# A change to a kernel

A Trainium2 kernel in Tile for eight cores. Each change is traced through the code before it is run; then its result is given, and at the end why.

## The inputs

From the reference program:

~~~python
D_MODEL = 2048
BATCH = 1
SEQ = 256
DEPTH = 1
GRID_W = 64
CTX_LEN = 256
D_FF = 5632
N_MOD = 9
RET_HEADS = 8
RET_DK = 64
RET_DV = 128
RET_CHUNK = 128
RET_ROPE_BASE = 10000.0
MLA_HEADS = 8
MLA_Q_RANK = 512
MLA_KV_RANK = 256
MLA_NOPE = 128
MLA_ROPE = 64
MLA_V = 128
AXIAL_BASE = 10000.0
Q_BLOCK = 128
RMS_EPS = 1e-6
GN_EPS = 1e-5
MIX_OUT = RET_HEADS * RET_DV + MLA_HEADS * MLA_V
SPLITS = (RET_HEADS * RET_DK, RET_HEADS * RET_DK, RET_HEADS * RET_DV, RET_HEADS * RET_DV,
          MLA_Q_RANK, MLA_KV_RANK, MLA_ROPE)
MIX_IN = sum(SPLITS)
kernel_name = "hymba_retention_mla_macaron_dit"
_drawn_inputs = setup_float32
def setup_float32(seed: int = 0) -> dict:
    key = jax.random.key(0)
    ks = jax.random.split(key, 24)
    f32 = jnp.float32
    def nrm(k, shape, scale):
        return jax.random.normal(k, shape, f32) * scale
    gam = 1.0 - 2.0 ** (-5.0 - jnp.arange(RET_HEADS, dtype=f32))
    decay_logit = jnp.log(gam) - jnp.log1p(-gam)
    return {
        "x": nrm(ks[0], (BATCH, SEQ, D_MODEL), 1.0),
        "c": nrm(ks[1], (BATCH, D_MODEL), 1.0),
        "ctx": nrm(ks[2], (BATCH, CTX_LEN, D_MODEL), 1.0),
        "c_ctx": nrm(ks[3], (D_MODEL,), 1.0),
        "ada_w": nrm(ks[4], (DEPTH, D_MODEL, N_MOD * D_MODEL), 0.5 * D_MODEL ** -0.5),
        "ada_b": nrm(ks[5], (DEPTH, N_MOD * D_MODEL), 0.02),
        "norm1_g": 1.0 + nrm(ks[6], (DEPTH, D_MODEL), 0.02),
        "ffn1_w_in": nrm(ks[7], (DEPTH, D_MODEL, 2 * D_FF), D_MODEL ** -0.5),
        "ffn1_w_out": nrm(ks[8], (DEPTH, D_FF, D_MODEL), D_FF ** -0.5),
        "norm2_g": 1.0 + nrm(ks[9], (DEPTH, D_MODEL), 0.02),
        "mix_w_in": nrm(ks[10], (DEPTH, D_MODEL, MIX_IN), D_MODEL ** -0.5),
        "ret_decay_fwd": decay_logit[None, :] + nrm(ks[11], (DEPTH, RET_HEADS), 0.05),
        "ret_decay_bwd": decay_logit[None, :] + nrm(ks[12], (DEPTH, RET_HEADS), 0.05),
        "mla_q_norm_g": 1.0 + nrm(ks[13], (DEPTH, MLA_Q_RANK), 0.02),
        "mla_w_uq": nrm(ks[14], (DEPTH, MLA_Q_RANK, MLA_HEADS * (MLA_NOPE + MLA_ROPE)), MLA_Q_RANK ** -0.5),
        "mla_kv_norm_g": 1.0 + nrm(ks[15], (DEPTH, MLA_KV_RANK), 0.02),
        "mla_w_ukv": nrm(ks[16], (DEPTH, MLA_KV_RANK, MLA_HEADS * (MLA_NOPE + MLA_V)), MLA_KV_RANK ** -0.5),
        "mix_w_out": nrm(ks[17], (DEPTH, MIX_OUT, D_MODEL), MIX_OUT ** -0.5),
        "norm3_g": 1.0 + nrm(ks[18], (DEPTH, D_MODEL), 0.02),
        "ffn2_w_in": nrm(ks[19], (DEPTH, D_MODEL, 2 * D_FF), D_MODEL ** -0.5),
        "ffn2_w_out": nrm(ks[20], (DEPTH, D_FF, D_MODEL), D_FF ** -0.5),
        "final_norm_g": 1.0 + nrm(ks[21], (D_MODEL,), 0.02),
    }
def setup_float32(seed=0):
    import zlib
    import numpy as np
    out = dict(_drawn_inputs(seed))
    spreads = {}
    factors = {'ada_b': 2.892,
     'norm1_g': 8.0,
     'norm2_g': 8.0,
     'mla_q_norm_g': 8.0,
     'mla_w_uq': 2.944,
     'mla_kv_norm_g': 8.0,
     'norm3_g': 23.654,
     'final_norm_g': 7.788}
    for name, (base, spread) in spreads.items():
        noise = np.random.default_rng([zlib.crc32(name.encode()), seed]).standard_normal(out[name].shape)
        drawn = base * np.exp(spread * noise) if base else spread * noise
        out[name] = __import__('jax').numpy.asarray(drawn.astype(out[name].dtype))
    for name, factor in factors.items():
        out[name] = (out[name] * factor).astype(out[name].dtype)
    return out
def setup_inputs():
    return {k: jnp.asarray(v).astype(jnp.bfloat16) for k, v in setup_float32(0).items()}
~~~

## The kernel

This version passes the check below. Parts that the changes do not touch are left out, as marked.

~~~python
import math
import numpy as np
from concourse import mybir
import concourse.bass as bass
BF = mybir.dt.bfloat16
HF = mybir.dt.float16
F32 = mybir.dt.float32
F32R = mybir.dt.float32r
AF = mybir.ActivationFunctionType
OP = mybir.AluOpType
AX = mybir.AxisListType
ALL8 = ("core_a", "core_b", "hbm")
RG = [list(range(8))]
P = 128
D = 2048
FS = 704
EPS = 1e-6
GN_EPS = 1e-5
DEPTH = 4.4
MLA_SCALE = 192.0 ** -0.5
def input_shard_spec():
    return {
# ... lines 23 to 38 left out
C_COSR, C_SINR, C_TABQ, C_TABKC, C_TABKS = 0, 512, 1024, 1280, 1536
C_ROT, C_E, C_ER = 1792, 1856, 2112
C_END = 2368
def _const_table():
# ... lines 43 to 64 left out
    for hh in range(2):
        for uu in range(32):
            for o in (0, 64):
                for b in (32, 96):
                    t[b + uu, C_E + 128 * hh + o + 32 * hh + uu] = 1.0
                    t[b + uu, C_ER + 128 * hh + o + 32 * hh + (uu + 16) % 32] = 1.0
    return t.astype(np.float16)
def kernel(tc, ins, outs):
    nc = tc.nc
    out = outs[0]
    sy, ve, sc_, gp, te = nc.sync, nc.vector, nc.scalar, nc.gpsimd, nc.tensor
    ET = mybir.EngineType
    import contextlib
    es = contextlib.ExitStack()
    with es:
        pool = es.enter_context(tc.sbuf_pool(name="sbuf", bufs=1))
        pp = es.enter_context(tc.psum_pool(name="ps", bufs=1))
        es.enter_context(tc.manual_schedule(engines={ET.PE, ET.SP, ET.Pool, ET.DVE, ET.Activation}))
        def st(shape, dt, name, tag=None, bufs=None):
            kw = {}
            if tag:
                kw["tag"] = tag
            if bufs:
                kw["bufs"] = bufs
            return pool.tile(shape, dt, name=name, **kw)
        def bank(name, dt=F32, n=512):
            return pp.tile([P, n], dt, name=name, tag="b", bufs=8)
        mm_last = [None]
        def mm(o, l, r, start, stop):
            mm_last[0] = te.matmul(o, l, r, start=start, stop=stop, skip_group_check=True)
        dep_info = mybir.DependencyInfo(mybir.DependencyClass.Sync, mybir.DependencyReason.DATA)
        def gate(inst, dep):
            tc.add_manual_dep(inst.ins, dep.ins.name, dep_info, reason="queue order")
            return inst
        queued = []
        def ld(dst, src, cost, dep=None):
            d = sy.dma_start(out=dst, in_=src)
            total = (queued[-1][1] if queued else 0.0) + cost
            old = [q for q in queued if q[1] <= total - DEPTH]
            if old:
                gate(d, old[-1][0])
            if dep is not None:
                gate(d, dep)
            queued.append((d, total))
            return d
        cvec = st([P, 2, 16], BF, "cvec")
        sc_.dma_start(out=cvec[:, 0, :], in_=ins["c"][0].rearrange("(p k) -> p k", p=P))
        sc_.dma_start(out=cvec[:, 1, :], in_=ins["c_ctx"].rearrange("(p k) -> p k", p=P))
        xin = st([P, 4, 256], BF, "xin")
        sc_.dma_start(out=xin[:, 0:2, :], in_=ins["x"][0].rearrange("(t p) d -> p t d", p=P))
# ... lines 115 to 118 left out
        sc_.dma_start(out=rows[18:20, :], in_=ins["norm1_g"][0].rearrange("(h p) -> h p", p=P))
# ... lines 120 to 122 left out
        def load_ada(j, dep=None):
            tiles = []
            for hk in range(2):
                t = st([P, 8, 256], BF, f"ada{j}_{hk}", tag="ada", bufs=4)
                ld(t[:], aw[:, 8 * hk:8 * hk + 8, bass.ds(pid * 256 + D * j, 256)], 1.59, None if hk else dep)
                tiles.append(t)
            return tiles
        def load_ada_half(t, j, hk, dep=None):
            ld(t[:, 8 * hk:8 * hk + 8], aw[:, 8 * hk:8 * hk + 8, bass.ds(pid * 256 + D * j, 256)], 1.59, dep)
            return t[:, 8 * hk:8 * hk + 8]
        def load_win(wt, name, ks, dep=None):
            w = ins[name][0].rearrange("(k p) (g c) -> p k g c", p=P, g=2)
            for n, k in enumerate(ks):
                ld(wt[:, k], w[:, k, :, bass.ds(pid * FS, FS)], 1.09, dep if n == 0 else None)
        def load_wout(name, dep):
            wo = st([P, 8, 5, 256], BF, name + "_t", tag="wout")
            wh = st([P, 4, 256], BF, name + "_h", tag="wouth")
            w = ins[name][0].rearrange("(r f) c -> r f c", f=FS)
            for r in range(8):
                ld(wo[:, r], w[r, 0:640].rearrange("(i p) c -> p i c", p=P), 0.99, None if r else dep)
            w2 = ins[name][0].rearrange("(q e f) c -> e f q c", e=2, f=FS)
            for e in range(2):
                ld(wh[64 * e:64 * e + 64], w2[e, 640:704], 0.4)
            return wo, wh
        ada = {1: load_ada(1)}
        ab = ins["ada_b"][0].rearrange("(j d) -> j d", d=D)
# ... lines 149 to 156 left out
        gp.iota(di[:], pattern=[[-128, 2], [1, 256]], base=0, channel_multiplier=-1,
                allow_small_or_imprecise_dtypes=True)
        ve.tensor_copy(ident[:], identf[:])
        identr = st([P, P], F32R, "identr")
# ... lines 161 to 173 left out
        def bcast(cc, sem, dst, src, pat="R p f -> S p R f"):
            return cc.remote_dma_broadcast_einops(dst, src, remote_sem=sem, repeat=pat)
        def send_a2a(cc, sem, dst, src):
            inc = cc.remote_dma_broadcast_einops(dst, src, remote_sem=sem, rearrange="R p S f -> S p R f")
            cc.wait_inc(sem, inc, acquire=[dst])
        def send(cc, sem, dst, src, pat="R p f -> S p R f"):
            inc = bcast(cc, sem, dst, src, pat)
            cc.wait_inc(sem, inc, acquire=[dst])
        def rsqrt(dst, src, n):
            gp.tensor_tensor(dst, src, mhalf[:, 0:n], OP.pow)
        def rsqrt_sum(rcv, n, name):
            tot = st([P, n], F32, name + "t", tag="rst", bufs=3)
            r = st([P, n], F32R, name, tag="rs", bufs=6)
            ve.tensor_reduce(tot[:], rcv.rearrange("p r n -> p n r"), AX.X, OP.add)
            rsqrt(r[:], tot[:], n)
            return r
        def row_bcast(cols_, name):
            b = bank(name)
            for i in range(cols_.shape[1]):
                mm(b[:, 128 * i:128 * i + 128], cols_[:, i:i + 1].broadcast_to([P, P]), identr[:], i == 0, True)
            return b
        def warm(n, name):
            b = bank("warm" + name)
            for i in range(n):
                mm(b[:, 0:256], ident[:], xT[:, 0, 0:256], i == 0, i == n - 1)
# ... lines 199 to 204 left out
        rcl = st([P, 2, 8, 256], HF, "rcl", tag="rcl")
        psl = st([P, 2, 8, 256], HF, "psl", tag="psl")
# ... lines 207 to 210 left out
        ccA = blkA.__enter__()
        cc = ccA
        if True:
# ... lines 214 to 223 left out
            def x_T(seg):
                for t in range(2 * seg, 2 * seg + 2):
                    for j in range(2):
                        te.transpose(px[:, 512 * j + 128 * t:512 * j + 128 * t + 128], xin[:, t, 128 * j:128 * j + 128], ident[:])
                ve.tensor_copy(xT[:, :, 256 * seg:256 * seg + 256],
                               px[:].rearrange("p (j f) -> p j f", j=2)[:, :, 256 * seg:256 * seg + 256])
# ... lines 230 to 235 left out
            ve.tensor_scalar(colp[:], cols[:, 0:18], 1.0, None, OP.add)
            def gemv(j, now=True, hs=(0, 1), g=None):
                g = g or bank(f"g{j}")
                for h in hs:
                    for k in range(16):
                        mm(g[:, 2 * h:2 * h + 2], ada[j][k // 8][:, k % 8, 128 * h:128 * h + 128], scc[:, k, :],
                           h == 0 and k == 0, k == 15)
                if now:
                    gemv_out(j, g)
                return g
            def gemv_out(j, g):
                for h in range(2):
                    c = 9 * h + j
                    src = g[h][:, 0:2] if isinstance(g, list) else g[:, 2 * h:2 * h + 2]
                    dst = mod[:, j, h, :]
                    if j in (1, 4, 7):
                        gcol = 18 + 2 * (j // 3) + h
                        ve.tensor_scalar(dst, src, colp[:, c:c + 1], cols[:, gcol:gcol + 1], OP.add, OP.mult)
                    elif j in (2, 8):
                        ve.tensor_scalar(dst, src, cols[:, c:c + 1], 32.0 if j == 2 else 0.5, OP.add, OP.mult)
                    else:
                        ve.tensor_scalar(dst, src, cols[:, c:c + 1], None, OP.add)
# ... lines 258 to 262 left out
            def scale_x(seg):
                for j in range(2):
                    ve.scalar_tensor_tensor(tmps[seg][:, j, :], xT[:, j, 256 * seg:256 * seg + 256],
                                            mod[:, 1, j, seg:seg + 1], rbx[seg][:, 0:256], OP.mult, OP.mult)
            scale_x(0)
            gz = [bank("g00"), bank("g01")]
            for kh in range(2):
                for h in range(2):
                    for k in range(8):
                        mm(gz[h][:, 0:2], ada[0][kh][:, k, 128 * h:128 * h + 128], scc[:, 8 * kh + k, :],
                           kh == 0 and k == 0, kh == 1 and k == 7)
            ve.tensor_scalar(tmps[0][:, 0, :], tmps[0][:, 0, :], cols[:, 0:1], None, OP.add)
            sc_.activation(tmps[0][:, 1, :], tmps[0][:, 1, :], AF.Identity, bias=cols[:, 9:10])
# ... lines 276 to 280 left out
            g0c = st([P, 1], F32, "g0c")
            ve.tensor_copy(g0c[:], gz[1][:, 0:1])
            sc_.activation(hss[0][:, 1, :], tmps[0][:, 1, :], AF.Identity, bias=g0c[:])
            KS = [0, 2, 4, 6, 8, 10, 12, 14, 1, 3, 5, 7, 9, 11, 13, 15]
            load_win(win1, "ffn1_w_in", KS[2:3], hs0)
            gate(gp.memset(cell[:], 0.0), queued[-1][0])
            send(cc, sm[2], hlv[2], hss[0][:, 1, :])
            load_win(win1, "ffn1_w_in", KS[3:4])
            sy.dma_start(out=xin[:, 2:4, :], in_=ins["ctx"][0].rearrange("(t p) d -> p t d", p=P))
            for t in range(2, 4):
                sc_.activation(sqd[:, 1, :], xin[:, t, :], AF.Square, accum_out=ssx[:, t:t + 1], scale=D ** -0.5)
            ve.tensor_scalar(ssx[:, 2:4], ssx[:, 2:4], EPS / 8, None, OP.add)
            send(cc, sm[6], ssB[:], ssx[:, 2:4])
            rxc = rsqrt_sum(ssB[:], 2, "rxc")
            def ctx_in():
                rbx.append(row_bcast(rxc[:], "rbx1"))
                scale_x(1)
                sc_.activation(hss[1][:, 0, :], tmps[1][:, 0, :], AF.Identity, bias=mod[:, 0, 0, 1:2])
                ve.tensor_scalar(hss[1][:, 1, :], tmps[1][:, 1, :], mod[:, 0, 1, 1:2], None, OP.add)
            warm(9, "a")
            load_win(win1, "ffn1_w_in", KS[4:8])
            for i, nm in enumerate(["norm2_g", "norm3_g"]):
                sy.dma_start(out=rows2[2 * i:2 * i + 2, :], in_=ins[nm][0].rearrange("(h p) -> h p", p=P))
            sy.dma_start(out=rows2[4:6, :], in_=ins["final_norm_g"].rearrange("(h p) -> h p", p=P))
            load_win(win1, "ffn1_w_in", KS[8:12])
            sy.dma_start(out=rows2[6:7, 64:128], in_=ins["mla_q_norm_g"][0:1, :])
            sy.dma_start(out=rows2[7:8, 64:96], in_=ins["mla_kv_norm_g"][0:1, :])
            sy.dma_start(out=lgx[:, 0:1], in_=ins["ret_decay_fwd"][0:1, 0:1].broadcast_to([P, 1]))
            sy.dma_start(out=lgx[:, 1:2], in_=ins["ret_decay_bwd"][0:1, 0:1].broadcast_to([P, 1]))
            load_win(win1, "ffn1_w_in", KS[12:16])
            wout1 = st([P, 5, 2048], BF, "wout1_t", tag="wout")
            wouth1 = st([P, 1024], BF, "wout1_h", tag="wouth")
            w1o = ins["ffn1_w_out"][0]
            for e in range(2):
                ld(wouth1[64 * e:64 * e + 64, :], w1o[640:704, 1024 * e:1024 * e + 1024], 0.4)
            for q in range(2):
                for i in range(5):
                    quarter = lambda ap: ap.rearrange("p (h q c) -> p h q c", h=2, q=2)[:, :, q, :]
                    wl = ld(quarter(wout1[:, i, :]), quarter(w1o[128 * i:128 * i + 128, :]), 0.8)
                    if (q, i) == (1, 0):
                        h1c_after = wl
            ada[2] = load_ada(2)
            ada[3] = load_ada(3)
            ada[4] = load_ada(4)
            dum = st([P, 2], F32, "dum")
            def preload(func):
                sc_.activation(dum[:, 0:1], mhalf[:, 0:1], func)
            a_l = st([P, 6, 256], HF, "a_l", tag="as")
            a_c = st([P, 6, 256], HF, "a_c", tag="as")
            dec = st([P, 4, 256], BF, "dec")
            def decay():
                lgf = st([P, 2], F32, "lgf")
                ta = st([P, 2], F32, "ta")
                tb = st([P, 2], F32, "tb")
                ve.tensor_scalar(tb[:], lgx[:], -1.0, None, OP.mult)
                ve.tensor_tensor(ta[:], lgx[:], tb[:], OP.max)
                sc_.activation(ta[:], ta[:], AF.Exp, scale=-1.0)
                sc_.activation(ta[:], ta[:], AF.Ln, bias=1.0)
                ve.tensor_scalar(tb[:], lgx[:], 0.0, None, OP.min)
                ve.tensor_tensor(lgf[:], tb[:], ta[:], OP.subtract)
                nlgb = st([P, 1], F32, "nlgb")
                ve.tensor_scalar(nlgb[:], lgf[:, 1:2], -1.0, None, OP.mult)
                lg256 = st([P, 2], F32, "lg256")
                ve.tensor_scalar(lg256[:], lgf[:], 256.0, None, OP.mult)
                t1 = st([P, 2, 256], F32, "t1b", tag="t1")
                t2 = st([P, 2, 256], F32, "t2b", tag="t2")
                ve.tensor_scalar(t1[:], di[:], 0.0, lgf[:, 0:1], OP.max, OP.mult)
                ve.tensor_scalar(t2[:], di[:], 0.0, nlgb[:, 0:1], OP.min, OP.mult)
                ve.tensor_tensor(t1[:], t1[:], t2[:], OP.add)
                sc_.activation(dec[:, 0:2, :], t1[:], AF.Exp)
                e1 = st([P, 2, 256], F32, "e1", tag="t1")
                e2 = st([P, 2, 256], F32, "e2", tag="t2")
                sc_.activation(e1[:], di[:], AF.Exp, scale=lgf[:, 0:1], bias=lg256[:, 0:1])
                sc_.activation(e2[:], di[:], AF.Exp, scale=nlgb[:, 0:1], bias=lg256[:, 1:2])
                ve.tensor_tensor(dec[:, 2:4, :], e1[:], e2[:], OP.add)
                preload(AF.Silu)
            wh = st([P, 16, 128], BF, "wh")
            def ffn_pairs(wt, h, a, nm, kouter, ascale, hooks={}):
                def evac(i, b):
                    sg = st([P, 256], F32, f"sg{nm}{i}", tag="sg", bufs=2)
                    if i < 5:
                        sc_.activation(sg[:], b[:, 0:256], AF.Silu)
                        ve.scalar_tensor_tensor(a[:, i, :], b[:, 256:512], ascale, sg[:], OP.mult, OP.mult)
                    else:
                        sc_.activation(sg[64:128, :], b[0:64, 0:256], AF.Silu)
                        for e in range(2):
                            ve.scalar_tensor_tensor(a[64 * e:64 * e + 64, 5, :], b[64:128, 0:256], ascale, sg[64:128, :], OP.mult, OP.mult)
                def pair(i, b, k, first, last, cs=(0, 1)):
                    for c0, rhs in [h(k)[c] for c in cs if c < len(h(k))]:
                        c1 = c0 + rhs.shape[-1]
                        st_ = first and c0 == 0
                        if i < 5:
                            mm(b[:, c0:c1], wt[:, k, 0, 128 * i:128 * i + 128], rhs, st_, last)
                            mm(b[:, 256 + c0:256 + c1], wt[:, k, 1, 128 * i:128 * i + 128], rhs, False, last)
                        else:
                            mm(b[:, c0:c1], wh[:, KS.index(k), :], rhs, st_, last)
                if kouter:
                    bs = [bank(f"A{nm}{i}") for i in range(6)]
                    half = lambda n: ve.tensor_copy(wh[:, n, :].rearrange("p (g c) -> p g c", g=2), wt[:, KS[n], :, 640:704])
                    for n, k in enumerate(KS):
                        for cs in ((0,), (1,)) if n == 0 else ((0, 1),):
                            for i in range(5):
                                pair(i, bs[i], k, n == 0, n == 15, cs)
                        half(n)
                        if n in hooks:
                            hooks[n]()
                    for n, k in enumerate(KS):
                        pair(5, bs[5], k, n == 0, n == 15)
                    for i in range(6):
                        evac(i, bs[i])
                else:
                    for i in range(6):
                        b = bank(f"A{nm}{i}")
                        for n, k in enumerate(KS):
                            pair(i, b, k, n == 0, n == 15)
                        evac(i, b)
                        if i in hooks:
                            hooks[i]()
            ffn_pairs(win1, lambda k: [(0, hlv[2][:, k // 2, :])] if k % 2 else [(128 * c, hlv[c][:, k // 2, :]) for c in range(2)], a_l, "l", True, 2.0 ** -6, {6: lambda: x_T(1), 8: lambda: (ctx_in(), decay())})
            gate(gp.memset(cell[:], 0.0), h1c_after)
            send(cc, sm[3], hc[:], hss[1][:].rearrange("p j f -> p (j f)"))
            def late_cols():
                cps2 = bank("cps2", BF, 1024)
                te.transpose(cps2[:, 0:32], rows2[:], ident[0:32, 0:32])
                ve.tensor_copy(cols[:, 20:28], cps2[:, 0:8])
                ve.tensor_copy(fng[:], cols[:, 24:26])
            fng = st([P, 2], F32R, "fng")
            late_cols()
            mw = st([P, 16, 512], BF, "mw")
            mwd = ins["mix_w_in"][0].rearrange("(k p) c -> p k c", p=P)
            mwp = ((128, 64, pid * 64 + 512), (192, 32, pid * 32 + 3584), (224, 32, (pid % 2) * 32 + 3840),
                   (0, 64, pid * 64), (64, 64, pid * 64 + 3072),
                   (256, 128, pid * 128 + 1024), (384, 128, pid * 128 + 2048))
            def load_mw(pieces, dep=None):
                for i, (lo, n, off) in enumerate(pieces):
                    for kh in range(2):
                        ld(mw[:, 8 * kh:8 * kh + 8, lo:lo + n], mwd[:, 8 * kh:8 * kh + 8, bass.ds(off, n)], n * 0.0114)
            load_mw(mwp)
        rr = {}
        def ffn_out(cc, sems, a, ps, rc, nm, after_j=None, mid_j=None):
            bb = [[bank(f"B{nm}{j}{q}") for q in range(4)] for j in range(2)]
            def mms(j, i, Ss, first, last):
                for S in Ss:
                    if i < 5:
                        lhs, rhs = wout1[:, i, 256 * S + 128 * j:256 * S + 128 * j + 128], a[:, i, :]
                    else:
                        c0, e = 256 * (S % 4) + 128 * j, 64 * (S // 4)
                        lhs, rhs = wouth1[e:e + 64, c0:c0 + 128], a[e:e + 64, 5, :]
                    oc = 256 * (S % 2)
                    mm(bb[j][S // 2][:, oc:oc + 256], lhs, rhs, first and S % 2 == 0, last)
            def out_copy(eng, j, s0, n):
                oc = 256 * (s0 % 2)
                return eng(ps[:, j, s0:s0 + n, :].rearrange("p s f -> p (s f)"), bb[j][s0 // 2][:, oc:oc + 256 * n])
            for j in range(2):
                for i in range(5):
                    mms(j, i, (0, 4, 1, 5), j == 0 and i == 0, j == 1 and i == 4)
                if j == 0:
                    mms(0, 5, (0, 4, 1, 5), False, True)
                out_copy(sc_.copy, j, 0, 2)
                out_copy(sc_.copy, j, 4, 2)
                if mid_j:
                    mid_j(j)
                if j == 0:
                    mms(0, 5, (2, 6, 3, 7), True, False)
                    mms(1, 5, (0, 4, 1, 5), True, False)
                    mms(1, 5, (2, 6, 3, 7), True, False)
                for i in range(5):
                    mms(j, i, (2, 3), False, i == 4)
                out_copy(sc_.copy, j, 2, 2)
                for S, e in ((6, ve.tensor_copy), (7, sc_.copy)):
                    for i in range(5):
                        mms(j, i, (S,), False, i == 4)
                    last = out_copy(e, j, S, 1)
                send_a2a(cc, sems[j], rc[:, j], ps[:, j])
                if after_j:
                    rr["ev"] = last
                    after_j(j)
            return last
        def x1_from(seg, src, j):
            ve.scalar_tensor_tensor(x1T[seg][:, j, :], src, mod[:, 2, j, seg:seg + 1],
                                    xT[:, j, 256 * seg:256 * seg + 256], OP.mult, OP.add)
        class Norm:
            def __init__(self, xt, seg, jsc, jsh, nm, hdt=HF, down=1.0):
                self.down = down
                self.xt, self.seg, self.jsc, self.jsh, self.nm, self.hdt = xt, seg, jsc, jsh, nm, hdt
                self.sq = st([P, 2, 256], BF, "sq" + nm, tag="sq", bufs=2)
            def square(self, j):
                self.last = sc_.activation(self.sq[:, j, :], self.xt[:, j, :], AF.Square, scale=D ** -0.5 * self.down)
            def sums(self, cc, sem, ssr):
                b = bank("ssp" + self.nm)
                for t in range(2):
                    for j in range(2):
                        mm(b[:, t:t + 1], self.sq[:, j, 128 * t:128 * t + 128], ones[:, 0:1], t == 0 and j == 0, j == 1)
                s = st([P, 2], F32, "ss" + self.nm, tag="ss", bufs=2)
                self.slast = ve.tensor_scalar(s[:], b[:, 0:2], EPS / 8 * self.down ** 2, None, OP.add)
                send(cc, sem, ssr[:], s[:])
                self.ssr = ssr
            def rstd(self):
                self.r = rsqrt_sum(self.ssr[:], 2, "r" + self.nm)
            def apply(self, cc, sem, dst):
                nm = self.nm
                rb = row_bcast(self.r[:], "rb" + nm)
                hs = st([P, 2, 256], self.hdt, "hs" + nm, tag="hs", bufs=2)
                for j in range(2):
                    tmp = st([P, 256], F32, f"ht{nm}{j}", tag="ht", bufs=2)
                    ve.scalar_tensor_tensor(tmp[:], self.xt[:, j, :], mod[:, self.jsc, j, self.seg:self.seg + 1],
                                            rb[:, 0:256], OP.mult, OP.mult)
                    last = sc_.activation(hs[:, j, :], tmp[:], AF.Identity, bias=mod[:, self.jsh, j, self.seg:self.seg + 1])
                send(cc, sem, dst[:], hs[:].rearrange("p j f -> p (j f)"))
                self.hlast = last
        ssl = st([P, 8, 2], F32, "ssl")
        ssc = st([P, 8, 2], F32, "ssc")
        pcl = st([P, 8, 4], F32, "pcl")
        pcc = st([P, 8, 2], F32, "pcc")
        nl = Norm(x1T[0], 0, 4, 3, "l2")
        DOWN = 1.0 / 16.0
        ncx = Norm(x1T[1], 1, 4, 3, "c2", down=DOWN)
        ffn_out(ccA, ccA.sems[4:6], a_l, psl, rcl, "l", lambda j: j and gemv(2))
        def x1_sum(seg, rc, j, norm):
            t1a = st([P, 4, 256], HF, f"tr4{seg}{j}", tag="t1")
            ve.tensor_tensor(t1a[:], rc[:, j, 0:4], rc[:, j, 4:8], OP.add)
            t2a = st([P, 2, 256], HF, f"tr2{seg}{j}", tag="t2")
            ve.tensor_tensor(t2a[:], t1a[:, 0:2], t1a[:, 2:4], OP.add)
            t3a = st([P, 256], F32, f"tr1{seg}{j}", tag="ht", bufs=2)
            ve.tensor_tensor(t3a[:], t2a[:, 0], t2a[:, 1], OP.add)
            x1_from(seg, t3a[:], j)
            norm.square(j)
        for j in range(2):
            x1_sum(0, rcl, j, nl)
        blkA.__exit__(None, None, None)
        h2l = st([P, 8, 512], HF, "h2l", tag="hl")
        h2c = st([P, 2, 8, 257], HF, "h2c", tag="rcl")
        rcc = st([P, 2, 8, 256], HF, "rcc", tag="rcc")
        lat = st([P, 8192], HF, "lat")
        rcq = lat[0:64, 0:2048].rearrange("p (r f) -> p r f", r=8)
        rkl = lat[0:64, 2048:4096].rearrange("p (r f) -> p r f", r=8)
        rkc = lat[64:128, 2048:4096].rearrange("p (r f) -> p r f", r=8)
        mixr = lat[:, 4096:6144].rearrange("p (r f) -> p r f", r=8)
        mixm = lat[:, 6144:8192].rearrange("p (r f) -> p r f", r=8)
        hk = lambda h, k: h[:, k // 2, (k % 2) * 256:(k % 2) * 256 + 256]
        win2 = st([P, 16, 2, FS], BF, "win2_t", tag="win")
        with tc.collective(replica_groups=RG, sems=14,
                           shared_outs=[ssl[:], h2l[:], rcc[:], ssc[:], h2c[:], lat[:], pcl[:], pcc[:]]) as cc:
            sm = cc.sems
            zc = st([P, 2, 257], HF, "zc", tag="hs", bufs=2)
            def ctx_half(j):
                x1_sum(1, rcc, j, ncx)
                return ve.tensor_scalar(zc[:, j, 0:256], x1T[1][:, j, :], mod[:, 4, j, 1:2], None, OP.mult)
            def ctx_send(j):
                send(cc, sm[(3, 13)[j]], h2c[:, j], zc[:, j, :])
            def mid_ctx():
                nl.sums(cc, sm[11], ssl)
                nl.rstd()
                gemv(3)
                gemv(4)
                ve.tensor_scalar(mod[:, 4, :, 1], mod[:, 4, :, 1], DOWN, None, OP.mult)
                for j in range(2):
                    ve.tensor_copy(zc[:, j, 256:257], mod[:, 3, j, 1:2])
            ctab = st([P, C_END], HF, "ctab_s")
            ld(ctab[:], nc.inline_tensor(_const_table(), name="ctab")[:, :], 1.8)
            wuq = st([P, 4, 256], BF, "wuq")
            ld(wuq[:, :, 0:192], ins["mla_w_uq"][0].rearrange("(k p) c -> p k c", p=P), 1.1)
            wukv = st([P, 2, 256], BF, "wukv")
            ld(wukv[:], ins["mla_w_ukv"][0].rearrange("(k p) c -> p k c", p=P), 0.4)
            ffn_pairs(win1, lambda k: [(0, hc[:, k // 2, (k % 2) * 256:(k % 2) * 256 + 256])], a_c, "c", False, 2.0 ** -6, {1: mid_ctx, 3: lambda: nl.apply(cc, sm[12], h2l)})
            ada[5] = load_ada(5, nl.hlast)
            for a0 in range(2):
                ve.tensor_copy(wuq[:, :, 192:256].rearrange("p k (h a u) -> p k h a u", h=2, a=2)[:, :, :, a0, :],
                               wuq[:, :, 128:192].rearrange("p k (h a u) -> p k h a u", h=2, a=2)[:, :, :, 1 - a0, :])
            scr = [None, None, None]
            stags = ("psl", "hc", "psc")
            spos = [0, 0]
            def sct(shape, nm):
                n = int(np.prod(shape[1:]))
                if spos[1] + n > 4096:
                    spos[0], spos[1] = spos[0] + 1, 0
                if scr[spos[0]] is None:
                    scr[spos[0]] = st([P, 4096], HF, f"scr{spos[0]}", tag=stags[spos[0]])
                v = scr[spos[0]][0:shape[0], spos[1]:spos[1] + n]
                spos[1] += n
                return v if len(shape) == 2 else v.rearrange("p (a f) -> p a f", a=shape[1])
            pB, pA = bank("pB"), bank("pA")
            qk = sct([P, 512], "qk")
            qkr = sct([P, 512], "qkr")
            qkc = sct([P, 256], "qkc")
            gp.memset(scr[0][64:128, 0:1280], 0.0)
            cks = sct([64, 256], "cks")
            cqs = sct([64, 256], "cqs")
            vret = sct([P, 4, 128], "vret")
            rgs = sct([P, 2, 128], "rgs")
            ckp = sct([P, 2, 512], "ckp")
            qn = sct([P, 256], "qn")
            qro = sct([P, 256], "qro")
            knT = sct([P, 512], "knT")
            kr = sct([P, 512], "kr")
            vm = sct([P, 4, 128], "vm")
            ckc = sct([P, 256], "ckc")[64:128]
            yb = sct([P, 2, 128], "yb")
            ms = sct([P, 256], "ms")
            mr = sct([P, 256], "mr")
            sd = st([P, 4, 256], BF, "sd", tag="xin")
            rbs = st([P, 512], F32, "rbs", tag="di")
            for k in range(16):
                mm(pB[:, 0:256], mw[:, k, 128:256], hk(h2l, k), k == 0, k == 15)
            sc_.activation(cks[:], pB[64:128, 0:256], AF.Copy, scale=cols[64:128, 27:28])
            send(cc, sm[4], rkl, cks[:])
            ve.tensor_copy(qk[0:64, 256:512], pB[0:64, 0:256])
            sc_.activation(sqB[64:96, :], pB[64:96, 0:256], AF.Square, scale=256 ** -0.5)
            for k in range(16):
                mm(pA[:, 0:256], mw[:, k, 0:128], hk(h2l, k), k == 0, k == 15)
            sc_.activation(cqs[:], pA[64:128, 0:256], AF.Copy, scale=cols[64:128, 26:27])
            send(cc, sm[5], rcq, cqs[:])
            ve.tensor_copy(qk[0:64, 0:256], pA[0:64, 0:256])
            sc_.activation(sqA[64:128, :], pA[64:128, 0:256], AF.Square, scale=512 ** -0.5)
            load_win(win2, "ffn2_w_in", KS[0:8])
            def lat_mid(j):
                if j:
                    return
                ada[6] = load_ada(6, rr["ev"])
                load_win(win2, "ffn2_w_in", KS[8:9])
                pcs = bank("pcs")
                for tt in range(2):
                    mm(pcs[:, tt:tt + 1], sqA[:, 128 * tt:128 * tt + 128], ones[:, 0:1], tt == 0, True)
                for tt in range(2):
                    mm(pcs[:, 2 + tt:3 + tt], sqB[:, 128 * tt:128 * tt + 128], ones[:, 0:1], False, True)
                pcv = st([P, 4], F32, "pcv")
                ve.tensor_scalar(pcv[:], pcs[:, 0:4], EPS / 8, None, OP.add)
                send(cc, sm[6], pcl[:], pcv[:])
                prot = rr["prot"] = bank("prot")
                mm(prot[:], ctab[:, C_ROT:C_ROT + 128], qk[:], True, True)
                r1 = st([64, 512], F32, "r1", tag="t1")
                r2 = st([64, 512], F32, "r2", tag="t2")
# ... lines 613 to 615 left out
            def mid_c(j):
                if j:
                    ctx_half(0)
                    rr["ql"] = rsqrt_sum(pcl[:], 4, "rql")
# ... lines 620 to 623 left out
            for a in range(4):
                (sc_.copy if a % 2 else ve.tensor_copy)(ckp[32 * a:32 * a + 32, :, 0:256], rkl[0:32, a:8:4, :])
            def proj_v(t, pv, ks):
                for k in ks:
                    mm(pv[:, 0:256], h2l[:, k // 2, (k % 2) * 256 + 128 * t:(k % 2) * 256 + 128 * t + 128],
                       mw[:, k, 256:512], k == 0, k == 15)
            def evac_v(t, pv):
                ve.tensor_copy(vret[:, t, :], pv[:, 0:128])
                sc_.activation(rgs[:, t, :], pv[:, 128:256], AF.Silu)
# ... lines 633 to 635 left out
            sc_.activation(rbs[:, 0:256], rbq[:, 0:256], AF.Copy, scale=MLA_SCALE)
            load_win(win2, "ffn2_w_in", KS[9:10], sc_.copy(rbs[:, 256:512], rbq[:, 256:512]))
            ctx_half(1)
            ctx_send(1)
# ... lines 640 to 642 left out
            def half2(e, n0, n1):
                k0, k1 = KS[n0], KS[n1 - 1] + 1
                e(wh[:, n0:n1, :].rearrange("p n (g c) -> p n g c", g=2), win2[:, k0:k1:2, :, 640:704])
            half2(gp.tensor_copy, 0, 8)
            pq = bank("pq")
            for m in range(2):
                for k in range(4):
                    mm(pq[:, 256 * m:256 * m + 256], wuq[:, k, 128 * m:128 * m + 128],
                       lat[:, 512 * k:512 * k + 256], m == 0 and k == 0, k == 3)
            pk = bank("pk")
            for k in range(2):
# ... lines 654 to 666 left out
            def proj_c(ks):
                for k in ks:
                    mm(pBc[:, 0:257], mw[:, k, 128:256], h2c[:, k % 2, k // 2, :], k == 0, k == 15)
# ... lines 670 to 681 left out
            def ret_scores(half):
                for e in range(2):
                    lhs = qkr[:, 256 + 128 * e:384 + 128 * e] if half == 0 else qkc[:, 128 * e:128 * e + 128]
                    mm(rs_[half][:, 256 * e:256 * e + 256], lhs, qkr[:, 0:256], e == 0, True)
            def ret_decay(half):
                ve.tensor_tensor(sd[:, 2 * half:2 * half + 2, :].rearrange("p a f -> p (a f)"), rs_[half][:],
                                 dec[:, 2 * half:2 * half + 2, :].rearrange("p a f -> p (a f)"), OP.mult)
            ret_scores(0)
            R2 = st([P, 256], F32, "R2", tag="sg", bufs=2)
            sc_.copy(R2[:], rbc2[:, 0:256])
            sc_.copy(k1[:], pe1[:, 0:256])
            sc_.copy(k2[:], pe2[:, 0:256])
            gp.tensor_tensor(k1[:], k1[:], ctab[:, C_TABKC:C_TABKC + 256], OP.mult)
            shc = st([P, 3], F32, "shc")
# ... lines 696 to 712 left out
            def ctx_v(t, ks=range(16)):
                for k in ks:
                    mm(pvc[t][:, 0:128], h2c[:, k % 2, k // 2, 128 * t:128 * t + 128], mw[:, k, 256:384], k == 0, k == 15)
            def ctx_v_out(t):
                ve.scalar_tensor_tensor(vret[:, 2 + t, :], pvc[t][:, 0:128], ncx.r[:, t:t + 1], shr[:], OP.mult, OP.add)
# ... lines 718 to 720 left out
            for tt in range(2):
                mm(pcs2[:, tt:tt + 1], sqC[:, 128 * tt:128 * tt + 128], ones[:, 0:1], tt == 0, True)
            pcv2 = st([P, 2], F32, "pcv2")
            pc_last = ve.tensor_scalar(pcv2[:], pcs2[:, 0:2], EPS / 8, None, OP.add)
# ... lines 725 to 727 left out
            pvr = row_bcast(shs[:], "pvr")
            sc_.copy(shr[:], pvr[:, 0:128])
            ctx_v(1)
            ret_decay(1)
            ctx_v_out(0)
            def ckp_c(a, e):
                e(ckp[32 * a:32 * a + 32, :, 256:512], rkc[0:32, a:8:4, :])
            ckp_c(0, ve.tensor_copy)
            ckp_c(2, sc_.copy)
            rkvc = rsqrt_sum(pcc[:], 2, "rkvc")
            ctx_v_out(1)
# ... lines 739 to 747 left out
            def load_ada8(q, dep=None):
                ld(ada8[:, 4 * q:4 * q + 4], aw[:, 4 * q:4 * q + 4, bass.ds(pid * 256 + D * 8, 256)], 0.8, dep)
# ... lines 750 to 752 left out
            for hh in range(2):
                mm(pe3[:, 0:256], ctab[96:128, C_E + 128 * hh:C_E + 128 * hh + 128], lat[96:128, 2048 + 256 * hh:2304 + 256 * hh], hh == 0, hh == 1)
            sc_.copy(kr[:, 256:512], pe3[:, 0:256])
            py = bank("py")
            mv = st([P, 2, 2], F32, "mv")
            for t in range(2):
                for j in range(4):
                    mm(py[:, 128 * t:128 * t + 128], sd[:, j, 128 * t:128 * t + 128], vret[:, j, :], t == 0 and j == 0, j == 3)
            prg = bank("prg")
            for t in range(2):
                mm(prg[:, 128 * t:128 * t + 128], rgs[:, t, :], ident[:], t == 0, True)
            rbc = row_bcast(rkvc[:], "rbc")
            rbcs = st([P, 256], F32, "rbcs", tag="t1")
            sc_.copy(rbcs[:], rbc[:, 0:256])
            sc_.copy(rgT[:], prg[:, 0:256])
            for k in range(2):
                mm(pk[:, 256:512], wukv[:, k, 0:128], ckp[:, k, 256:512], False, k == 1)
            gr = st([P, 2], F32, "gr")
            gv = st([P, 2], F32, "gv")
# ... lines 772 to 784 left out
            for t in range(2):
                mm(pos_[t][:], qro[:, 128 * t:128 * t + 128], kr[:], True, False)
            pvm = bank("pvm")
            def v_m(t):
                for k in range(2):
                    mm(pvm[:, 128 * t:128 * t + 128], ckp[:, k, 128 * t:128 * t + 128], wukv[:, k, 128:256],
                       t == 0 and k == 0, k == 1)
            def vm_out(t):
                rv_ = rkvl[:, t:t + 1] if t < 2 else rkvc[:, t - 2:t - 1]
                sc_.activation(vm[:, t, :], pvm[:, 128 * t:128 * t + 128], AF.Copy, scale=rv_.bitcast(F32))
# ... lines 795 to 798 left out
            for t in range(2):
                mm(pos_[t][:], qn[:, 128 * t:128 * t + 128], knT[:], False, True)
            g6 = gemv(6, False, (0,))
            v_m(2)
            v_m(3)
            warm(3, "s")
            gemv(6, False, (1,), g6)
            nm_ = [st([P, 1], F32, f"nm{t}", tag="nm", bufs=2) for t in range(2)]
            rsum = [st([P, 1], F32, f"rsum{t}", tag="rsum", bufs=2) for t in range(2)]
            prs = [sct([P, 512], "pr") for t in range(2)]
            def neg_max(t):
                ve.tensor_reduce(nm_[t][:], pos_[t][:], AX.X, OP.max, negate=True)
            def exp_(t):
                sc_.activation(prs[t][:], pos_[t][:], AF.Exp, bias=nm_[t][:], accum_out=rsum[t][:])
# ... lines 813 to 821 left out
            for u in range(2):
                mm(pyt[:, 128 * u:128 * u + 128], yb[:, u, :], ident[:], u == 0, True)
            ve.tensor_tensor(mr[:], pyt[:, 0:256], rgT[:], OP.mult)
            send(cc, sm[9], mixr, mr[:])
# ... lines 826 to 828 left out
            def p_tr(t):
                for h in range(2):
                    ppt = bank(f"ppt{t}{h}")
                    for kt in range(2):
                        c0 = 128 * kt
                        mm(ppt[:, c0:c0 + 128], prs[t][:, 256 * h + c0:256 * h + c0 + 128], ident[:], kt == 0, True)
                    p_last = (sc_.copy if t else ve.tensor_copy)(pts[t][:, 256 * h:256 * h + 256], ppt[:, 0:256])
            def r_inv(t):
                with nc.allow_low_precision(reason="12-bit operand of the broadcast matmul"):
                    ve.reciprocal(rinv[:, t:t + 1], rsum[t][:])
            def r_row(t):
                rbi = row_bcast(rinv[:, t:t + 1], f"rbi{t}")
                sc_.copy(rbis[:, 128 * t:128 * t + 128], rbi[:, 0:128])
            r_inv(0)
            p_tr(0)
            g7 = gemv(7, False, (0,))
            p_tr(1)
            r_inv(1)
            g5 = gemv(5, False, (0,))
            r_row(0)
            def p_v(t):
                po = bank(f"po{t}")
                for kt in range(4):
                    mm(po[:, 0:128], vm[:, kt, :], pts[t][:, 128 * kt:128 * kt + 128], kt == 0, kt == 3)
                return ve.tensor_tensor(ms[:, 128 * t:128 * t + 128], po[:, 0:128], rbis[:, 128 * t:128 * t + 128], OP.mult)
            p_v(0)
            r_row(1)
# ... lines 856 to 859 left out
            gemv_out(6, g6)
            gemv(7, False, (1,), g7)
            gemv(5, False, (1,), g5)
            gemv_out(7, g7)
            gemv_out(5, g5)
            preload(AF.Silu)
            half2(sc_.copy, 8, 12)
            x2T = st([P, 2, 256], F32, "x2T", tag="x1c")
            n3 = Norm(x2T, 0, 7, 6, "l3")
            pm = [bank("pm0"), bank("pm1")]
            for j in range(2):
                for r in range(8):
                    mm(pm[j][:, 0:256], wo[:, r, 128 * j:128 * j + 128], mixr[:, r, :], r == 0, False)
            for j in range(2):
                for r in range(8):
                    mm(pm[j][:, 0:256], wo[:, 8 + r, 128 * j:128 * j + 128], mixm[:, r, :], False, r == 7)
            x1m = st([P, 2, 256], F32, "x1m", tag="di")
            m57 = st([P, 2], F32, "m57")
# ... lines 878 to 881 left out
            def mix_evac(j):
                x2_last[0] = ve.scalar_tensor_tensor(x2T[:, j, :], pm[j][:, 0:256], mod[:, 5, j, 0:1], x1T[0][:, j, :], OP.mult, OP.add)
                n3.square(j)
# ... lines 885 to 891 left out
        with tc.collective(replica_groups=RG, sems=15,
# ... lines 893 to 904 left out
            pgn = row_bcast(fng[:], "pgn")
            g8 = gemv(8, False)
            x2b = st([P, 4, 256], HF, "x2b", tag="xin")[:, 0:2]
            sc_.copy(grow[:, 256:512], pgn[:, 0:256])
            for h in range(2):
                sc_.copy(grow[64 * h:64 * h + 64, 128:256], pgn[64 * h:64 * h + 64, 128 * h:128 * h + 128])
            def w_scale(e, r):
                e.tensor_tensor(wout2[:, r], wout2[:, r], g8row.unsqueeze(1).broadcast_to([P, 5, 256]), OP.mult)
            def wh_scale(e):
                e.tensor_tensor(wouth2[:], wouth2[:], g8row.unsqueeze(1).broadcast_to([P, 4, 256]), OP.mult)
# ... lines 915 to 936 left out
            CS = ((0, 128), (128, 257))
            def h3_mm(i, bg, bu, ns, cs=CS):
                for n in ns:
                    k = KS[n]
                    for c0, c1 in ((0, 257),) if k % 2 else cs:
                        rhs = h3v[-1 if k % 2 else c0][:, k // 2, :]
                        if i == 5:
                            mm(bg[:, c0:c1], wh[:, n, :], rhs, n == 0 and c0 == 0, n == 15)
                        else:
                            for b, g in ((bg, 0), (bu, 1)):
                                mm(b[:, c0:c1], win2[:, k, g, 128 * i:128 * i + 128], rhs, n == 0 and c0 == 0, n == 15)
            order = (5, 0, 1, 2, 3, 4)
            NE = 3
# ... lines 950 to 953 left out
            for c0, c1 in CS:
                for m in range(NE):
                    h3_mm(order[m], *gu[m], range(8), ((c0, c1),))
                    if c0 == 0 and m == 1:
                        n3.sums(cc, sm[0], ss3)
                        sc_.copy(x2b, x2T[:])
                        load_win(win2, "ffn2_w_in", KS[12:16], x2_last[0])
                        wout2, wouth2 = load_wout("ffn2_w_out", None)
# ... lines 962 to 966 left out
            for m in range(6):
                if m >= NE:
                    gu.append((bank(f"G{order[m]}"), bank(f"U{order[m]}")))
                if m == 0:
                    pg = row_bcast(m8[:], "pg")
                    sc_.copy(g8row, pg[:, 0:256])
                    for r in range(3):
                        w_scale(gp, r)
# ... lines 975 to 977 left out
                if m == 0:
                    rb3 = row_bcast(n3.r[:], "rb3")
                    sc_.copy(R3[:], rb3[:, 0:256])
                act_tile(m, order[m], *gu[m])
                if m == 5:
# ... lines 983 to 994 left out
            def store(q, n, lo, hi):
                t, d = TOK[n]
                o = out[0, 128 * t + d.start:128 * t + d.stop, :].rearrange("p (r f) -> p r f", r=8)
                return q.dma_start(out=o[:, lo:hi], in_=ots[n][d, lo:hi])
            def send_all(cc, sem, pairs):
                inc = 0
                for dst, src in pairs:
                    inc += bcast(cc, sem, dst, src)
                cc.wait_inc(sem, inc, acquire=[dst for dst, src in pairs])
            TOK = ((0, slice(0, 128)), (1, slice(0, 64)), (1, slice(64, 128)))
            fb = [None] * 3
            def chunk_mm(n):
# ... lines 1007 to 1012 left out
                for j in range(2):
                    o = (0, 128 * j) if n == 0 else (64 * j, 0)
                    mm(b[o[0]:o[0] + np_, o[1]:o[1] + 128], x2b[:, j, c], ident[:], j == 0 or n > 0, False)
                for q in range(4):
                    for po_, c0, c1 in hs:
                        mm(b[po_:po_ + np_, 0:w], act2[0][:, 2 * q, 0, c], wouth2[:, q, c0:c1], False, False)
                for i in range(5):
                    m = i + 1
                    for r in range(8):
                        for po_, c0, c1 in hs:
                            mm(b[po_:po_ + np_, 0:w], act2[m // 2][:, r, m % 2, c], wout2[:, r, i, c0:c1], False, i == 4 and r == 7)
            def chunk_out(n):
                t, d = TOK[n]
# ... lines 1026 to 1039 left out
                for i, pair in enumerate(pv_):
                    send_all(cc, sm[(6, 7)[n] if n < 2 else 12 + i], [pair] if n != 1 else pv_)
                    if n == 1:
                        break
                return y
            def norm(n):
                d = TOK[n][1]
                tot = st([P, 1], F32, f"rft{n}", tag="rst", bufs=3)
                rf = st([P, 1], F32, f"rf{n}", tag="rs", bufs=6)
                ve.tensor_reduce(tot[d], sfr[n][d].rearrange("p r n -> p (r n)"), AX.X, OP.add)
                if n < 2:
                    gp.tensor_tensor(rf[d], tot[d], mhalf[d, 0:1], OP.pow)
                else:
                    sc_.activation(tot[d], tot[d], AF.Sqrt)
                    ve.reciprocal(rf[d], tot[d])
                return rf
            def scale(e, n, rf, lo, hi, c0=0, c1=256):
                d = TOK[n][1]
                if e is sc_:
                    e.activation(ots[n][d, lo:hi, c0:c1], yr[d, n, lo:hi, c0:c1], AF.Copy, scale=rf[d])
                else:
                    e.tensor_scalar(ots[n][d, lo:hi, c0:c1], yr[d, n, lo:hi, c0:c1], rf[d], None, OP.mult)
# ... lines 1062 to 1080 left out
~~~

## The check

Each version is built for the chip and then run in the instruction-level simulator with its race detector on. The run must end, and the outputs must be finite and agree with the reference within bounds. A version can fail by a data race, a semaphore race, a deadlock, NaN or inf, wrong values, a read of memory that it has not written, or a refusal by the build. The simulator fills memory that was never written with NaN and refuses most reads of bytes that still belong to an earlier tile. Tile gives a tile its slot at its first write; tiles of one tag take their slots in the order in which the code first writes them, while other ready work may be reordered; a deadlock over slots is found when the kernel is built.

## Change 1, to the kernel above

~~~diff
--- before.py
+++ after.py
@@ -418,6 +418,7 @@
             load_mw(mwp)
         rr = {}
         def ffn_out(cc, sems, a, ps, rc, nm, after_j=None, mid_j=None):
+            place = {0: (0, 0), 1: (0, 256), 4: (1, 0), 5: (1, 256), 2: (2, 0), 6: (2, 256), 7: (3, 0), 3: (3, 256)}
             bb = [[bank(f"B{nm}{j}{q}") for q in range(4)] for j in range(2)]
             def mms(j, i, Ss, first, last):
                 for S in Ss:
@@ -426,11 +427,11 @@
                     else:
                         c0, e = 256 * (S % 4) + 128 * j, 64 * (S // 4)
                         lhs, rhs = wouth1[e:e + 64, c0:c0 + 128], a[e:e + 64, 5, :]
-                    oc = 256 * (S % 2)
-                    mm(bb[j][S // 2][:, oc:oc + 256], lhs, rhs, first and S % 2 == 0, last)
+                    q, oc = place[S]
+                    mm(bb[j][q][:, oc:oc + 256], lhs, rhs, first and S in (0, 4, 2, 7), last)
             def out_copy(eng, j, s0, n):
-                oc = 256 * (s0 % 2)
-                return eng(ps[:, j, s0:s0 + n, :].rearrange("p s f -> p (s f)"), bb[j][s0 // 2][:, oc:oc + 256 * n])
+                q, oc = place[s0]
+                return eng(ps[:, j, s0:s0 + n, :].rearrange("p s f -> p (s f)"), bb[j][q][:, oc:oc + 256 * n])
             for j in range(2):
                 for i in range(5):
                     mms(j, i, (0, 4, 1, 5), j == 0 and i == 0, j == 1 and i == 4)
@@ -441,16 +442,13 @@
                 if mid_j:
                     mid_j(j)
                 if j == 0:
-                    mms(0, 5, (2, 6, 3, 7), True, False)
+                    mms(0, 5, (2, 7, 3, 6), True, False)
                     mms(1, 5, (0, 4, 1, 5), True, False)
-                    mms(1, 5, (2, 6, 3, 7), True, False)
-                for i in range(5):
-                    mms(j, i, (2, 3), False, i == 4)
-                out_copy(sc_.copy, j, 2, 2)
-                for S, e in ((6, ve.tensor_copy), (7, sc_.copy)):
+                    mms(1, 5, (2, 7, 3, 6), True, False)
+                for S in (2, 3, 6, 7):
                     for i in range(5):
                         mms(j, i, (S,), False, i == 4)
-                    last = out_copy(e, j, S, 1)
+                    last = out_copy(sc_.copy if S % 2 else ve.tensor_copy, j, S, 1)
                 send_a2a(cc, sems[j], rc[:, j], ps[:, j])
                 if after_j:
                     rr["ev"] = last
~~~

### Trace

**Step 1. The diff, hunk by hunk.**
- Hunk 1 adds a dict `place` in `ffn_out`, mapping each destination S to (bank q, column offset). Bank 0 holds S=0 at 0 and S=1 at 256. Bank 1 holds 4 and 5, bank 2 holds 2 and 6, and bank 3 holds 7 at 0 and 3 at 256.
- Hunk 2: `mms` takes `q, oc = place[S]`, with start flag `first and S in (0, 4, 2, 7)`. `out_copy` reads `bb[j][q]` from `place[s0]`.
- Hunk 3: the i=5 order for the second group becomes `(2, 7, 3, 6)` for both j. The tail becomes one loop over S = 2, 3, 6, 7, each with five matmuls and a one-S copy, on DVE for even S and ScalarE for odd S.
- Shapes, pool tags, semaphores and the `send_a2a` line are untouched.

**Step 2. Do copies read the right columns?**
`out_copy(sc_.copy, j, 0, 2)` reads bank 0 columns 0:512, which hold S=0 and S=1, into `ps[:, j, 0:2]`. `out_copy(sc_.copy, j, 4, 2)` reads bank 1, which holds S=4 and S=5, into slots 4:6. The tail copies use n=1: S=2 reads bank 2 at 0:256, S=3 bank 3 at 256:512, S=6 bank 2 at 256:512, and S=7 bank 3 at 0:256. All eight slots of `ps[:, j]` are written once, before `send_a2a`. The mapping is consistent.

**Step 3. Start flags and accumulation bits.**
By the Trainium skill's PSUM page, a starting matmul clears the written bits of the whole bank in the quadrants it writes, so where two groups are open at once in the same bank and quadrants, as here, only the first matmul there may start.
- For j=0, i=0, order (0, 4, 1, 5): S=0 starts bank 0, S=4 starts bank 1; 1 and 5 follow without a start and overwrite clear bits.
- For `mms(0, 5, (2, 7, 3, 6), True, False)`: S=2 starts bank 2, S=7 starts bank 3; 3 lands in bank 3 after 7, and 6 in bank 2 after 2.
- For j=1, both i=5 calls follow the same pattern on `bb[1]`, and i=0..4 come with `first` False.

In issue order every group starts once and receives six contributions (i=0..5). Sums are right if the writes land one at a time.

**Step 4. Slots of tag "b".**
First writes of the banks occur at the same points as before: two before the early copies, then two for j=0, then four for j=1. Without a middle hook that is eight tiles for eight slots. The j=0 banks are freed by copies printed before j=1's tail. Bank 2 of j=0 is held until the S=6 copy instead of the S=3 copy, still ahead of `after_j(0)`. No wait cycle appears from the printed lines. Part of `lat_mid` is left out; its use of `rr["ev"]`, which is set just before `after_j(j)`, points to that hook, after the j=0 banks have been copied.

**Step 5. Cross-engine bank sharing in the tail.**
DVE reads bank 2 for S=2 while TensorE writes bank 3 for S=3: different banks. S=6 then writes bank 2, which the DVE copy of S=2 may still be reading. These are two engines on one tile and bank, which Tile serialises. S=7 against the ScalarE copy of S=3 in bank 3 is the same case. DVE on bank 2 beside ScalarE on bank 3 is disjoint. These close on the tracked dependency between two engines.

**Step 6. Which rows of the array feed which bank at i=5?**
The line is `c0, e = 256 * (S % 4) + 128 * j, 64 * (S // 4)`, with operands `wouth1[e:e + 64, ...]` and `a[e:e + 64, 5, :]`. So S=0..3 contract over partitions 0–63 (row tile 0) and S=4..7 over 64–127 (row tile 64). Output is 128 partitions by 256 fp32 columns.

Before the change the bank was S // 2: banks 0 and 1 received only row tile 0, banks 2 and 3 only row tile 64. The order (2, 6, 3, 7) alternated row tiles, but always into different banks.

After the change:
- S=2: row tile 0, bank 2.
- S=7: row tile 64, bank 3.
- S=3: row tile 0, bank 3.
- S=6: row tile 64, bank 2.

S=7 and S=3 are consecutive TensorE instructions from different row tiles into one bank, on the same four quadrants.

**Step 7. Does anything order S=7 before S=3?**
Both are on the TensorE queue, with no wait between them. The skill's TensorE page says matmuls on different row tiles run concurrently, with starts about 4 ns apart, while 256 columns take over 100 ns to stream. Its PSUM page says different row tiles cannot access one bank at the same time, that software must ensure this, and that violations raise a collision at four or more fp32 columns. Here there are 256. The columns are disjoint (0:256 and 256:512), but the restriction is by bank. Tile gives two TensorE instructions only queue order, which is not enough across row tiles. The different start flag does not separate them either.

The first case is j=0, with S=7 and S=3 in `bb[0][3]`. It recurs for j=1 in `bb[1][3]`, and in the second use of `ffn_out`. S=2 and S=6 in bank 2, also from different row tiles, are separated by S=7 and S=3, with no wait between them.

**Step 8. The first group at i=5.**
The order (0, 4, 1, 5) uses rows 0, 64, 0, 64 and banks 0, 1, 0, 1. Each bank keeps one row tile, so this group stays clean. The i<5 matmuls contract over all 128 rows, so two of them do not form a pair of row tiles.

**Step 9. Weighing.**
Mapping, start flags, slots, engine copies and the final send hold up. The one fault is the mixing of row tiles in bank 3 (and, less directly, bank 2) at i=5, met in the first `ffn_out` call right after the early copies of j=0. It is an unordered pair of TensorE writes into one PSUM bank on every schedule, since the two instructions are adjacent with no wait. The forecast is a PSUM bank conflict reported as a race. The remaining doubt is whether the detector follows row tiles.

Verdict before the run: it fails with a data race (chance of passing: 14 in 100).

### Result

The version failed with a data race.

~~~text
concourse.bass_interp.WorkerRaceCondition: Worker process crashed during simulation: 1 (exit code 1), 2 (exit code 1), 3 (exit code 1), 4 (exit code 1), 5 (exit code 1), 6 (exit code 1), 7 (exit code 1), 8 (exit code 1)
Worker 1 raised bass_rust.PsumBankConflict: PSUM bank conflict (core 0): PE WRITE(Bl03_726) and the earlier PE WRITE(Bl03_726) both use PSUM bank 6, partitions 0-31, and nothing orders them: the earlier instruction is PE instruction #750 and engine PE is only synchronized with PE instructions through #696. PSUM collision: two Tensor Engine matmuls from different row tiles (stationary operands at SBUF partitions 64 and 0, tiling mode 64x128) write the same PSUM bank quadrant (partitions 0-127 and 0-127) without ordering. The PE array runs different row tiles of one tiling mode concurrently; on  [cut]
Prior Instruction I-758 :  PE Matmult out=[dt.float32@Bl03_726_set:[[512, 128], [1, 256]]] in=[dt.float16@a_l_348_set+99584:[[1536, 64], [1, 256]], dt.bfloat16@wout1_h_322_set+66304:[[1024, 64], [1, 128]]] start_tensor_calc=True stop_tensor_calc=False tile_size=(64, 128) tile_position=(64, 0) ldweights=False  layer=timed_kernel
Current Instruction I-759 :  PE Matmult out=[dt.float32@Bl03_726_set+256:[[512, 128], [1, 256]]] in=[dt.float16@a_l_348_set+1280:[[1536, 64], [1, 256]], dt.bfloat16@wout1_h_322_set+768:[[1024, 64], [1, 128]]] start_tensor_calc=False stop_tensor_calc=False tile_size=(64, 128) tile_position=(0, 0) ldweights=False  layer=timed_kernel
Prior Instruction Traceback:
File "kernel.py", line 496, in kernel
ffn_out(ccA, ccA.sems[4:6], a_l, psl, rcl, "l", lambda j: j and gemv(2))
File "kernel.py", line 445, in ffn_out
mms(0, 5, (2, 7, 3, 6), True, False)
File "kernel.py", line 431, in mms
mm(bb[j][q][:, oc:oc + 256], lhs, rhs, first and 
~~~

## Trying a fix

Steps 6 and 7 found this fault. I-758 is S=7 at `tile_position=(64, 0)`, I-759 is S=3 at `(0, 0)` and offset +256; both write Bl03_726, PSUM bank 6. The message is cut after "on". A repair must give each 64-row tile its own bank.

~~~diff
--- before.py
+++ after.py
@@ -419,5 +419,5 @@
         rr = {}
         def ffn_out(cc, sems, a, ps, rc, nm, after_j=None, mid_j=None):
-            place = {0: (0, 0), 1: (0, 256), 4: (1, 0), 5: (1, 256), 2: (2, 0), 6: (2, 256), 7: (3, 0), 3: (3, 256)}
+            place = {0: (0, 0), 1: (0, 256), 4: (1, 0), 5: (1, 256), 2: (2, 0), 3: (2, 256), 6: (3, 0), 7: (3, 256)}
             bb = [[bank(f"B{nm}{j}{q}") for q in range(4)] for j in range(2)]
             def mms(j, i, Ss, first, last):
@@ -429,5 +429,5 @@
                         lhs, rhs = wouth1[e:e + 64, c0:c0 + 128], a[e:e + 64, 5, :]
                     q, oc = place[S]
-                    mm(bb[j][q][:, oc:oc + 256], lhs, rhs, first and S in (0, 4, 2, 7), last)
+                    mm(bb[j][q][:, oc:oc + 256], lhs, rhs, first and S in (0, 4, 2, 6), last)
             def out_copy(eng, j, s0, n):
                 q, oc = place[s0]
@@ -443,11 +443,11 @@
                     mid_j(j)
                 if j == 0:
-                    mms(0, 5, (2, 7, 3, 6), True, False)
+                    mms(0, 5, (2, 6, 3, 7), True, False)
                     mms(1, 5, (0, 4, 1, 5), True, False)
-                    mms(1, 5, (2, 7, 3, 6), True, False)
-                for S in (2, 3, 6, 7):
+                    mms(1, 5, (2, 6, 3, 7), True, False)
+                for S in (2, 6, 3, 7):
                     for i in range(5):
                         mms(j, i, (S,), False, i == 4)
-                    last = out_copy(sc_.copy if S % 2 else ve.tensor_copy, j, S, 1)
+                    last = out_copy(sc_.copy if S // 4 else ve.tensor_copy, j, S, 1)
                 send_a2a(cc, sems[j], rc[:, j], ps[:, j])
                 if after_j:
~~~

Bank 2 now takes only S=2 and 3 from rows 0–63, bank 3 only S=6 and 7 from rows 64–127, for both j and both calls. S=2 and S=6 each start their bank once. The tail still alternates banks and copy engines, and eight bank tiles still fill eight slots in the same first-write order. The remaining risk is the moved copies: S=3 against the DVE copy of S=2 relies on tracked ordering, and a hidden second fault elsewhere is unlikely. Chance of passing: 92 in 100.

The patched version passed the check.

The run confirms the new bank map and order in the simulator; the patched version was not run on a chip. The patch cures the fault at its root. It gives up the tail order 2, 3, 6, 7 for 2, 6, 3, 7, but keeps alternating banks and engines.

"A repair must give each 64-row tile its own bank" is too strong: completion-ordered writes would also do. "from rows 0–63" holds only at i=5.

## Why change 1 failed

The rule comes from the message and the Trainium skill's PSUM page: matmuls from different row tiles of one tiling mode may not write one bank and quadrant unordered. Before the change, `bb[j][S // 2]` kept one row tile per bank at i=5.

A chip would be harmed: the same page measures this as error 1004 from four fp32 columns. The failing version on a chip: not run.

The trace in hindsight. The forecast was right, by the true cause. Steps 6 and 7 decided it.

Step 3, "every group starts once", is false: each bank starts once; only S=0, 4, 2 and 7 start, while S=1, 5, 3 and 6 rely on cleared bits. Step 4, "Bank 2 of j=0 is held until the S=6 copy instead of the S=3 copy", is false: with `bb[j][S // 2]`, bank 2 held S=4 and 5, freed by `out_copy(sc_.copy, j, 4, 2)`.

Step 4's placing of `lat_mid` was a guess. Step 9's doubt is settled: the detector follows row tiles. Whether bank 2's S=2 and S=6 pair would be reported stays unproved; the patched version lacks it.

To carry over. When a change regroups matmul outputs into PSUM banks, list each matmul's operand start partitions and tiling mode beside its bank: matmuls on fewer than 128 rows from different row tiles of one tiling mode must not share a bank and quadrant unless something beyond the TensorE queue orders them.
